# A change to a kernel

A Trainium2 kernel in raw Bass for eight cores. Each change is traced through the code before it is run; then its result is given, and at the end why.

## The inputs

From the reference program:

~~~python
D_MODEL = 1024
BATCH = 8
SEQ = 2048
DEPTH = 4
DEC_BATCH = 128
DEC_SEQ = 1
PAST_LEN = 16384
PAGE_SIZE = 128
CONV_WIDTH = D_MODEL // 2
CONV_HEADS = 8
CONV_K = 3
SSM_WIDTH = D_MODEL // 2
SSM_GROUP = 16
SSM_GROUPS = SSM_WIDTH // SSM_GROUP
SSM_STATE = 64
_FF_RAW = (8 * D_MODEL + 2) // 3
D_FF = ((_FF_RAW + 255) // 256) * 256
N_IN = 3 * CONV_WIDTH + SSM_WIDTH + 2 * D_MODEL
RMS_EPS = 1e-6
DT_MIN = 1e-3
DT_MAX = 1e-1
kernel_name = "gated_conv_s5_hybrid_step"
def setup_inputs(seed: int = 0) -> dict:
    key = jax.random.key(seed)
    ks = jax.random.split(key, 32)
    f32 = jnp.float32
    nrm = lambda k, s, sc: jax.random.normal(k, s, f32) * sc
    lam_im_base = jnp.pi * jnp.arange(SSM_STATE, dtype=f32)
    return {
        "x_prompt": nrm(ks[0], (BATCH, SEQ, D_MODEL), 1.0),
        "x_sample": nrm(ks[1], (DEC_BATCH, DEC_SEQ, D_MODEL), 1.0),
        "state_conv": nrm(ks[2], (DEPTH, DEC_BATCH, CONV_K - 1, CONV_WIDTH), 1.0),
        "state_ssm_re": nrm(ks[3], (DEPTH, DEC_BATCH, SSM_GROUPS, SSM_STATE), 0.5),
        "state_ssm_im": nrm(ks[4], (DEPTH, DEC_BATCH, SSM_GROUPS, SSM_STATE), 0.5),
        "norm1_g": 1.0 + nrm(ks[5], (DEPTH, D_MODEL), 0.02),
        "w_in": nrm(ks[6], (DEPTH, D_MODEL, N_IN), D_MODEL ** -0.5),
        "conv_w": nrm(ks[7], (DEPTH, CONV_K, CONV_WIDTH), CONV_K ** -0.5),
        "conv_b": nrm(ks[8], (DEPTH, CONV_WIDTH), 0.01),
        "ssm_lam_re": -0.5 + nrm(ks[9], (DEPTH, SSM_GROUPS, SSM_STATE), 0.01),
        "ssm_lam_im": lam_im_base + nrm(ks[10], (DEPTH, SSM_GROUPS, SSM_STATE), 0.01),
        "ssm_log_dt": jax.random.uniform(ks[11], (DEPTH, SSM_GROUPS), f32,
                                         math.log(DT_MIN), math.log(DT_MAX)),
        "ssm_b_re": nrm(ks[12], (DEPTH, SSM_GROUPS, SSM_STATE, SSM_GROUP), (2 * SSM_GROUP) ** -0.5),
        "ssm_b_im": nrm(ks[13], (DEPTH, SSM_GROUPS, SSM_STATE, SSM_GROUP), (2 * SSM_GROUP) ** -0.5),
        "ssm_c_re": nrm(ks[14], (DEPTH, SSM_GROUPS, SSM_GROUP, SSM_STATE), SSM_STATE ** -0.5),
        "ssm_c_im": nrm(ks[15], (DEPTH, SSM_GROUPS, SSM_GROUP, SSM_STATE), SSM_STATE ** -0.5),
        "ssm_d": nrm(ks[16], (DEPTH, SSM_WIDTH), 1.0),
        "w_glu": nrm(ks[17], (DEPTH, SSM_WIDTH, SSM_WIDTH), SSM_WIDTH ** -0.5),
        "b_glu": nrm(ks[18], (DEPTH, SSM_WIDTH), 0.01),
        "w_branch": nrm(ks[19], (DEPTH, CONV_WIDTH + SSM_WIDTH, D_MODEL), (D_MODEL // 2) ** -0.5),
        "w_out": nrm(ks[20], (DEPTH, D_MODEL, D_MODEL), (2 * DEPTH * D_MODEL) ** -0.5),
        "norm2_g": 1.0 + nrm(ks[21], (DEPTH, D_MODEL), 0.02),
        "w_gate_up": nrm(ks[22], (DEPTH, D_MODEL, 2 * D_FF), D_MODEL ** -0.5),
        "w_down": nrm(ks[23], (DEPTH, D_FF, D_MODEL), (2 * DEPTH * D_FF) ** -0.5),
        "final_g": 1.0 + nrm(ks[24], (D_MODEL,), 0.02),
    }
~~~

## The kernel

This version passes the check below. Parts that the changes do not touch are left out, as marked.

~~~python
import math
from contextlib import ExitStack
import numpy as np
import concourse.bass as bass
import concourse.mybir as mybir
from concourse.bass_utils import run_bass_kernel_spmd
F32 = mybir.dt.float32
BF16 = mybir.dt.bfloat16
ALU = mybir.AluOpType
AF = mybir.ActivationFunctionType
D = 1024
DEPTH = 4
NS = 16
# ... lines 14 to 62 left out
KINDS = ("proj", "ssm", "sum", "kfp", "par",
         "ut", "vcp", "acc", "ys", "gate", "sig", "silu", "sq", "rstd", "wbf", "bxb", "caf", "kfa", "sstb", "pex",
         "v", "cin", "tap", "ya", "h", "x", "utg", "m", "g", "hbf", "scan", "tw", "cm", "kfd", "fgx", "snew", "pv",
         "msk", "vs", "dd", "snc", "yb", "ysc")
# ... lines 67 to 76 left out
    def wait_ge(self, kind, *key):
        if self.counting:
            return
        v = self.counts.at[(kind,) + key]
        if self.seen.get(kind, 0) < v:
            self.seen[kind] = v
            self.eng.wait_ge(self.counts.sems[kind], v)
# ... lines 84 to 86 left out
    def wait_ge(self, sem, v):
        return self
# ... lines 89 to 112 left out
def build():
    nc = bass.Bass("TRN2", target_bir_lowering=False, dynamic_dma_scratch_size=4096)
    def din(name, shape):
        return nc.dram_tensor(name, list(shape), F32, kind="ExternalInput").ap()
    def dout(name, shape):
        return nc.dram_tensor(name, list(shape), F32, kind="ExternalOutput").ap()
    xp = din("xp", [2, 128, 8, 1024])
    xs = din("xs", [128, 8, NS])
    sst_in = din("sst", [DEPTH, 128, 2, 16, NS])
    scv_in = din("scv", [DEPTH, 128, 2, 4, NS])
    wseq = din("wseq", [DEPTH, 128, WLEN])
    pt_in = din("pt", [128, NPT])
    lam_in = din("lam", [128, 3, 64])
    bst_in = din("bst", [DEPTH, 128, 2, 256])
    bch_in = din("bch", [DEPTH, 4, 32, 512])
    c_in = din("cst", [DEPTH, 128, 2, 256])
    yp = dout("yp", [2, 128, 8, 1024])
    ysm = dout("ysm", [128, 8, NS])
    pconv_o = dout("pconv", [128, DEPTH, 2, 4])
    hc_o = dout("hc", [128, DEPTH, 2, 16])
    sconv_o = dout("sconv_o", [DEPTH, 128, 2, 4, NS])
    ssn_o = dout("ssn_o", [DEPTH, 128, 2, 16, NS])
    chd = nc.dram_tensor("chd", [5, DEPTH, 4, 2, 2, 4, 64], F32, kind="Internal").ap()
    kept = {"w": (8192, BF16), "c": (9216, BF16), "k": (4096, BF16), "t": (4096, F32)}
    kept = {z: nc.dram_tensor("kept_" + z, [DEPTH, 128, n], dt, kind="Internal").ap() for z, (n, dt) in kept.items()}
    es = ExitStack()
    def sb(name, shape, dt=F32):
        return es.enter_context(nc.sbuf_tensor(name, list(shape), dt))
    X = sb("X", [128, 8, NCOL])
    H = sb("H", [128, 8, NCOL], BF16)
    R = sb("R", [128, 16, NCOL], BF16)
    RING = sb("RING", [128, NSLOT, 2048], BF16)
    SCR = sb("SCR", [128, NSCR, 520])
    CIN0 = sb("CIN", [128, 256 + NCOL])
    TW = sb("TW", [128, 2, 16, 128])
    GS = sb("GS", [128, 2, 4, 128])
    HB2 = sb("HBF", [128, 2, 1032], BF16)
    HBF = HB2[:].rearrange("p h (r q k) -> p h r q k", r=2, q=4)
    V = sb("V", [128, 16, 2, 128], BF16)
    VS = sb("VS", [128, 16, NS], BF16)
    WBF = sb("WBF", [128, 2, 2, 16, 128], BF16)
    CAF = sb("CAF", [128, 2, 16, 9, 32], BF16)
    KF = sb("KF", [128, 16, 256], BF16)
    BXB = sb("BXB", [128, 2, 16, 32], BF16)
    PRS = sb("PRS", [128, 5, 512])
    AB = sb("AB", [128, 7, 64])
    HC = sb("HC", [128, DEPTH, 2, 16])
    CONVST = sb("CONVST", [128, DEPTH, 2, 4])
    PT = sb("PT", [128, NPT])
    IDF = sb("IDF", [128, 128])
    ID32 = sb("ID32", [128, 32])
    ONESB = sb("ONESB", [128, 128], BF16)
    MG2 = sb("MG2", [128, 2])
    EPSC = sb("EPSC", [128, 3])
    SST = sb("SST", [128, 2, 16, NS])
    SSTB = sb("SSTB", [128, 2, 16, NS], BF16)
    SNEW = sb("SNEW", [128, 2, 16, NS])
    SCV = sb("SCV", [128, 2, 4, NS])
    CINS = sb("CINS", [128, 4, NS])
    PS = es.enter_context(nc.psum_tensor("ps", [128, 8, 512], F32))
    CH = R[:, 0:2, :].rearrange("p a b -> p (a b)").bitcast(F32)[:, 0:640].rearrange("p (z c) -> p z c", z=10)
    TP = WBF[0:64].rearrange("p a b q c -> p (a b q c)").bitcast(F32)[:, 0:1280].rearrange("p (z c) -> p z c", z=10)
    CIN1 = R[:, 12:16, :].rearrange("p a b -> p (a b)").bitcast(F32)[:, 0:256 + NCOL]
    CINB = (CIN0[:], CIN1)
    CINF = R[:, 12:16, :].rearrange("p a b -> p (a b)").bitcast(F32)[:, 0:2048]
    VF = V[:].rearrange("p q h k -> p (q h k)").bitcast(F32).rearrange("p (f x) -> p f x", f=4)
    HF = [HB2[:, hb, :].bitcast(F32)[:, 0:512] for hb in range(2)]
    PW = (CIN0[:, 0:512], CIN0[:, 512:1024], CINF[:, 0:512], CINF[:, 512:1024])
    PA = (HF[0], HF[1], CINF[:, 1024:1536], CINF[:, 1536:2048])
    def rf32(a, b, n):
        return R[:, a:b, :].rearrange("p a b -> p (a b)").bitcast(F32)[:, 0:n]
    def table_inputs(it):
        if it:
            return [VF[:, f, :] for f in range(4)], PW, PA
        return ([rf32(4, 8, 2048)[:, 512 * f:512 * f + 512] for f in range(4)], [rf32(8, 12, 2048)[:, 512 * f:512 * f + 512] for f in range(4)],
                (HF[0], HF[1], rf32(2, 3, 512), rf32(3, 4, 512)))
    dma_kinds = ([f"w{i}" for i in range(NSLOT)] + [f"lx{b}{k}" for b in range(3) for k in range(2)]
                 + ["lxs", "lam", "pt", "bst", "cst", "sst", "scv",
                    "chd", "yst", "ystb", "scs0", "scs1", "ssn", "out"]
                 + [f"{k}{z}" for k in ("keep", "back") for z in "wckt"]
                 + [f"{k}{f}" for k in ("pbt", "pw", "pa4") for f in range(4)])
    sems = {k: es.enter_context(nc.semaphore(f"s_{k}")) for k in KINDS}
    sems.update({k: es.enter_context(nc.semaphore(f"d_{k}")) for k in dma_kinds})
    counts = Counts(sems)
    mark = counts.mark
    state = {"counting": True}
    BANK = {}
    SLOT = {}
    UNIT_END = {}
    def bc(ap, dims, off=0):
        return bass.AP(ap.tensor, ap.offset + off, [list(ap.ap[0])] + [list(x) for x in dims])
    def pcol(name, idx):
        r = PTB[name] + idx
        return PT[:, r:r + 1]
    def half_of(it):
        return it // DEPTH, it % DEPTH
    def blocks(it):
        return BLOCKS[it // DEPTH]
    def has_s(it):
        return it // DEPTH == SAMPLE_HALF
    def x_loaded(W, half, b, c0, n, kt):
        W.wait_ge(f"lx{b}{kt // 4}", half)
        if c0 + n > 1024:
            W.wait_ge("lxs", half)
    WBG = WBF[:].rearrange("p a b q c -> p (a b q c)").bitcast(F32)
    def gate_at(it, j, b, n):
        if it // DEPTH == 0:
            i = (2 * j + b) % 8
            if i < 4:
                return [("wbg", 2 * i + g, WBG[:, 1024 * i + 512 * g:1024 * i + 512 * g + n]) for g in range(2)]
            i -= 4
        else:
            i = (3 * j + b) % 9
            if i < 5:
                return [("wbg", 2 * i + g, WBG[:, 768 * i + 384 * g:768 * i + 384 * g + n]) for g in range(2)]
            i -= 5
        return [("scr", 2 * i + g, SCR[:, 2 * i + g, 0:n]) for g in range(2)]
    def kf_bank(it, r):
        return 7 if it else 4 + r % 4
    def wide(i, c0, n):
        return bc(SCR[:, i, 0:1], [[1, n]], c0)
    TWF = TW[:].rearrange("p r q k -> p (r q k)")
    def sig_at(it, b, mo, n):
        k = 4 * b + mo if it // DEPTH == 0 else (4 * b + mo) % 10
        w = 512 if it // DEPTH == 0 else 384
        return k, TWF[:, w * k:w * k + n]
    def x_before(it, which, kt, b):
        if which == "n2":
            return ("x", it, "wo", kt, b)
        if which == "n1" and it % DEPTH == 0:
            return None
        return ("x", it - 1 if which == "n1" else it, "fd1", kt, b)
    TAILJ = (4, 5, 6, 7)
    def tensor(e):
        W = Waits(e, counts, state["counting"])
        rel = {}
        st = {"u": 0, "banks": list(range(8)), "i": 0}
        def take(b):
            if b in rel:
                W.wait_ge(*rel[b])
            return b
        def ring():
            st["i"] = (st["i"] + 1) % len(st["banks"])
            return take(st["banks"][st["i"]])
        def unit(tag):
            i = st["u"]
            ui = i % NU
            assert UNITS[ui][0] == tag, (tag, UNITS[ui])
            st["u"] = i + 1
            slot = i % NSLOT
# ... lines 263 to 297 left out
        def kf_taps(it, r):
            bk = take(kf_bank(it, r))
            W.wait_ge("caf", it, 7, 1)
# ... lines 301 to 309 left out
            rel[bk] = ("kfd", it, r)
        H8 = [(k, k) for k in range(8)]
        def state_in(it, f):
            for bk in (0, 1):
                take(bk)
            if it < DEPTH:
                for hs in range(2):
                    W.wait_ge("wbf", it, 3, hs, 1)
# ... lines 318 to 330 left out
        def state_out(it, f):
# ... lines 332 to 334 left out
            if it < DEPTH:
                W.wait_ge("kfd", it, 7)
# ... lines 337 to 344 left out
            if it < DEPTH:
                W.wait_ge("caf", it, 8, 1)
# ... lines 347 to 558 left out
        def parameters():
            for z in range(10):
# ... lines 561 to 563 left out
                W.wait_ge("pv", "z")
                ins = e.matmul(PS[0:64, bk, 128 * (z % 4):128 * (z % 4) + 128], lhsT=CH[:, z, :], rhs=IDF[:], start=True, stop=True)
                rel[bk] = ("pv", "tp")
            ins.then_inc(*mark("par"))
        W.wait_ge("msk", "aff")
# ... lines 569 to 573 left out
        for it in range(NIT):
# ... lines 575 to 588 left out
    def scalar(e):
        W = Waits(e, counts, state["counting"])
# ... lines 591 to 599 left out
        def norm(it, which, n_id, b, c0, n):
            W.wait_ge("msk", "id")
# ... lines 602 to 623 left out
        def inputs(it):
            if it:
                W.wait_ge("keepw", it - 1)
            for f in range(4):
                for hs in (1, 0):
                    for g2 in range(2):
                        yield ("cm", it, "w", f, hs)
                        W.wait_ge("cm", it, "w", f, hs)
                        src = table_inputs(it)[0 if hs else 1][f]
                        act(WBF[:, hs, :, 4 * f:4 * f + 4, 64 * g2:64 * g2 + 64], src.rearrange("p (z q x) -> p z q x", z=2, q=4), AF.Copy,
                            scale=MG2[:, g2:g2 + 1]).then_inc(*mark("wbf", it, f, hs, g2))
        def outputs_begin(it):
            if it:
                W.wait_ge("keepc", it - 1)
            for g2 in range(2):
                h = slice(64 * g2, 64 * g2 + 64)
                yield ("cm", it, "bx")
                W.wait_ge("cm", it, "bx")
                act(BXB[h, :, :, 16 * g2:16 * g2 + 16], PQ[1][h], AF.Copy).then_inc(*mark("bxb", it, g2))
            yield from outputs(it, 0, 0)
        def outputs(it, m0, m1):
            for m in range(m0, m1 + 1):
                src = STC if m == 0 else PQ[1 + m % 2]
                for g2 in range(2):
                    h = slice(64 * g2, 64 * g2 + 64)
                    yield ("cm", it, "c", m)
                    W.wait_ge("cm", it, "c", m)
                    act(CAF[h, :, :, m, 16 * g2:16 * g2 + 16], src[h], AF.Copy).then_inc(*mark("caf", it, m, g2))
        def tables(it):
            yield from inputs(it)
            yield from outputs_begin(it)
            yield from outputs(it, 1, 8)
        def run(g):
            for _ in g:
                pass
        def kf_taps(it, r):
            if it:
                W.wait_ge("keepk", it - 1)
            W.wait_ge("kfp", it, r)
            act(KF[:, 2 * r:2 * r + 2, 128:256], PS[:, kf_bank(it, r), :].rearrange("p (q c) -> p q c", q=2)[:, :, 128:256], AF.Copy).then_inc(*mark("kfa", it, r, 3))
            for s4 in range(3):
                h = slice(32 * s4, 32 * s4 + 32)
                act(KF[h, 2 * r:2 * r + 2, 32 * s4 + 32:128], PS[h, kf_bank(it, r), :].rearrange("p (q c) -> p q c", q=2)[:, :, 32 * s4 + 32:128],
                    AF.Copy).then_inc(*mark("kfa", it, r, s4))
        def mixer(it):
            half, l = half_of(it)
            blks = blocks(it)
            nb = len(blks)
            if has_s(it):
                W.wait_ge("sst", l)
                act(SSTB[:], SST[:], AF.Copy).then_inc(*mark("sstb", it))
            def v_copy(f, b, c0, n):
                if b == 0:
                    slot(2 * (f % 2), ("cin", it, f, nb - 1), it, "v", f)
                    slot(2 * (f % 2) + 1, ("cin", it, f, nb - 1), it, "v+", f)
                W.wait_ge("proj", it, "v", f, b)
                act(wide(2 * (f % 2), c0, n), PS[:, BANK[it, "v", f, b], 0:n], AF.Copy).then_inc(*mark("vcp", it, f, b))
            def u_copy(f):
                if it:
                    W.wait_ge("ssm", it - 1, 3, "y", 1)
                for i in range(2):
                    W.wait_ge("proj", it, "u", f, i)
                    q = 4 * f + 2 * i
                    act(V[:, q:q + 2, :, :].rearrange("p q h k -> p (q h k)"), PS[:, BANK[it, "u", f, i], :], AF.Copy).then_inc(*mark("ut", it, f, i))
                if has_s(it):
                    W.wait_ge("proj", it, "us", f)
                    if it % DEPTH:
                        W.wait_ge("ssm", it - 1, "sy")
                    for rg in range(4):
                        act(VS[96:128, 4 * f + rg, :], PS[32 * rg:32 * rg + 32, BANK[it, "us", f], 0:NS], AF.Copy).then_inc(*mark("vs", it, f, rg))
            def taps_begin(f):
                i = 4 + 2 * (f % 2)
                slot(i, ("ya", it, f, nb - 1), it, "acc", f)
                slot(i + 1, ("ya", it, f, nb - 1), it, "acc+", f)
                ncol = 1040 if has_s(it) else 1024
                for b in range(nb):
                    W.wait_ge("cin", it, f, b)
                act(wide(i, 0, ncol), CINB[f % 2][:, 256:256 + ncol], AF.Identity, scale=pcol("cw", l * 12 + 8 + f),
                    bias=pcol("cb", l * 4 + f)).then_inc(*mark("acc", it, f))
            def gelu(f):
                if f > 1:
                    for bi in range(2):
                        W.wait_ge("ssm", it, f, "y", bi)
                        act(R[:, UT + f, 512 * bi:512 * bi + 512], PS[:, 2 + bi, :], AF.Gelu).then_inc(*mark("yb", it, f, bi))
                    return
                for rg in range(4):
                    W.wait_ge("ssm", it, f, "y", rg // 2)
                    for s4 in range(4):
                        src = PS[32 * s4:32 * s4 + 32, 2 + rg // 2, 256 * (rg % 2):256 * (rg % 2) + 256].rearrange("p (h k) -> p h k", h=2)
                        dst = bc(R[32 * rg:32 * rg + 32, YS + f, 128 * s4:128 * s4 + 1], [[512, 2], [1, 128]])
                        act(dst, src, AF.Gelu).then_inc(*mark("ys", it, f, rg, s4))
            def gate(j, b, c0, n):
                if j == 0:
                    W.wait_ge("ssm", it, 3, "b")
                    if it < DEPTH:
                        W.wait_ge("keepw", it)
                for (name, (kind, i, at), g) in zip(("ga", "gs"), gate_at(it, j, b, n), range(2)):
                    slot((kind, i) if kind == "wbg" else i, ("m", it, j, b), it, name, j, b)
                    W.wait_ge("proj", it, name, j, b)
                    act(at, PS[:, BANK[it, name, j, b], 0:n], AF.Sigmoid).then_inc(*mark("gate", it, j, b, g))
            for b, (c0, n) in enumerate(blks):
                v_copy(0, b, c0, n)
                v_copy(1, b, c0, n)
# ... lines 727 to 733 stand in the diff
                v_copy(2, b, c0, n)
            taps_begin(2)
            for b, (c0, n) in enumerate(blks):
                v_copy(3, b, c0, n)
            if it:
                gelu(0)
            taps_begin(3)
# ... lines 741 to 751 stand in the diff
                W.wait_ge("ssm", it, "sb")
                if l:
                    W.wait_ge("ssn", it - 1)
                act(SNEW[:].rearrange("p r q t -> p (r q t)"), PS[:, BANK[it, "sb"], :], AF.Copy).then_inc(*mark("snc", it))
                W.wait_ge("ssm", it, "sy")
                for rg in range(4):
                    act(R[32 * rg:32 * rg + 32, YS:YS + 4, 1024:1024 + NS],
                        PS[96:128, BANK[it, "sy"], 0:16 * NS].rearrange("p (f r t) -> p r f t", f=4, r=4)[:, rg], AF.Gelu).then_inc(*mark("ys", it, "s", rg))
            ahead = [(j, b) for j in range(8) for b in range(nb)][:8 if nb == 2 else 9]
            for i, (j, b) in enumerate(ahead):
                gate(j, b, *blks[b])
                if i == nb - 1:
                    gelu(2)
                if i == 2 * nb - 1:
                    gelu(3)
            W.wait_ge("scan", it, 3, "end")
            if it < DEPTH:
                W.wait_ge("keept", it)
            for b, (c0, n) in enumerate(blks):
                for mo in range(4):
                    k, at = sig_at(it, b, mo, n)
                    slot(("tw", k), ("utg", it, b, mo), it, "sig", b, mo)
                    W.wait_ge("proj", it, "glu", b, mo)
                    act(at, PS[:, BANK[it, "glu", b, mo], 0:n], AF.Sigmoid, bias=pcol("bg", l * 4 + mo), scale=1.0).then_inc(*mark("sig", it, b, mo))
            for j, b in [(j, b) for j in range(8) for b in range(nb)][len(ahead):]:
                gate(j, b, *blks[b])
        def ffn(it):
            blks = blocks(it)
            nb = len(blks)
            st = {"k": 0, "step": 0}
            g = tables(it + 1) if it + 1 < DEPTH else None
            nxt = next(g) if g is not None else None
            def step():
                nonlocal nxt
                st["step"] += 1
                for _ in range(2):
                    if nxt is not None and STEP.get(nxt, 999) < st["step"] - 1:
                        nxt = next(g, None)
            def silu(t, b, c0, n):
                i = slot(st["k"] % 5 + 3, ("g", it, t, b), it, "silu", t, b)
                st["k"] += 1
                W.wait_ge("proj", it, "g", t, b)
                act(SCR[:, i, 0:n], PS[:, BANK[it, "g", t, b], 0:n], AF.Silu).then_inc(*mark("silu", it, t, b))
            for pi, (t0, nt) in enumerate(FFN_PASSES):
                k0 = 0
                if pi == 0:
                    for b, (c0, n) in enumerate(blks):
                        for t in range(2):
                            silu(t, b, c0, n)
                    for b, (c0, n) in enumerate(blks):
                        silu(2, b, c0, n)
                    k0 = 3
                for t in range(t0 + k0, t0 + nt):
                    for b, (c0, n) in enumerate(blks):
                        silu(t, b, c0, n)
                        step()
                if pi == 1:
                    while nxt is not None:
                        nxt = next(g, None)
                for j in range(8 if pi == 0 else 4):
                    for b in range(nb):
                        if pi == 0:
                            step()
                        elif nb * j + b < 8 and it + 1 < DEPTH:
                            kf_taps(it + 1, nb * j + b)
        def parameters():
            v = PRS[:].rearrange("p a b -> p (a b)")
            def col(z):
                return v[:, 64 * z:64 * z + 64]
            W.wait_ge("msk", "id")
            W.wait_ge("pv", "in")
            act(col(3), col(2), AF.Exp).then_inc(*mark("pex", "dt"))
            W.wait_ge("pv", "th")
# ... lines 825 to 831 left out
        for it in range(NIT):
# ... lines 833 to 845 left out
    def vector(e):
        W = Waits(e, counts, state["counting"])
# ... lines 848 to 857 left out
        def norm(it, which, n_id, b, c0, n, kts=range(8)):
# ... lines 859 to 886 left out
            yield
            e.tensor_copy(TW[:, 1, :, 0:1], AB[:, 5, q0:q0 + 16].rearrange("p (q o) -> p q o", o=1)).then_inc(*own())
            done()
            n_ = 1
            tb = PRS[:].rearrange("p a b -> p (a b)")
            while n_ < 128:
                z1 = tb[:, 0:16 * n_].rearrange("p (q k) -> p q k", q=16)
                z2 = tb[:, 1024:1024 + 16 * n_].rearrange("p (q k) -> p q k", q=16)
                ar_, ai_ = TW[:, 0, :, 0:n_], TW[:, 1, :, 0:n_]
                br_ = bc(TW[:, 0, :, n_ - 1:n_], [[128, 16], [0, n_]])
                bi_ = bc(TW[:, 1, :, n_ - 1:n_], [[128, 16], [0, n_]])
                yield
                tt(z1, ar_, br_, ALU.mult).then_inc(*own())
                yield
                tt(z2, ai_, bi_, ALU.mult).then_inc(*own())
                yield
                done()
                tt(TW[:, 0, :, n_:2 * n_], z1, z2, ALU.subtract).then_inc(*own())
                done()
                yield
                tt(z1, ar_, bi_, ALU.mult).then_inc(*own())
                yield
                tt(z2, ai_, br_, ALU.mult).then_inc(*own())
                yield
                done()
                tt(TW[:, 1, :, n_:2 * n_], z1, z2, ALU.add).then_inc(*(own() if n_ < 64 else mark("tw", it)))
                done()
                if n_ == 64:
                    W.wait_ge("tw", it)
                n_ *= 2
            yield
        def cmul(it, out, s, mr, mi, *name):
            P, Q = PQ[3], PQ[4]
            yield
            tt(P, s, mr, ALU.mult).then_inc(*own())
            yield
            tt(Q, bass.AP(s.tensor, s.offset + 256, [list(s.ap[0]), [-256, 2], [1, 256]]), mi, ALU.mult).then_inc(*own())
            yield
            done()
            tt(out[:, 0, :], P[:, 0, :], Q[:, 0, :], ALU.subtract).then_inc(*own())
            yield
            tt(out[:, 1, :], P[:, 1, :], Q[:, 1, :], ALU.add).then_inc(*mark("cm", it, *name))
            STEP["cm", it, *name] = st["step"]
            W.wait_ge("cm", it, *name)
        def inputs(it):
            for f in range(4):
                B_, P_, A_ = (t[f] for t in table_inputs(it))
                pb, pw = (t.rearrange("p (z x) -> p z x", z=2) for t in (B_, P_))
                W.wait_ge(f"pbt{f}", it)
                W.wait_ge(f"pw{f}", it)
                yield from cmul(it, pb, pb, bc(P_, [[0, 2], [1, 256]]), bc(P_, [[0, 2], [1, 256]], 256), "w", f, 1)
                W.wait_ge(f"pa4{f}", it)
                yield from cmul(it, pw, pb, bc(A_, [[0, 2], [1, 256]]), bc(A_, [[0, 2], [1, 256]], 256), "w", f, 0)
        def v4(t):
            return t.rearrange("p z (q c) -> p z q c", q=16)
        def cmul_s(it, out, s, zr, zi, conj, *name):
            P, Q = PQ[3], PQ[4]
            q0 = 16 * (it % DEPTH)
            def cmr(z):
                return bc(AB[:, z, q0:q0 + 16], [[0, 2], [1, 16], [0, 16]])
            yield
            tt(v4(P), v4(s), cmr(zr), ALU.mult).then_inc(*own())
            yield
            sw = bass.AP(s.tensor, s.offset + 256, [list(s.ap[0]), [-256, 2], [16, 16], [1, 16]])
            tt(v4(Q), sw, cmr(zi), ALU.mult).then_inc(*own())
            yield
            done()
            tt(out[:, 0, :], P[:, 0, :], Q[:, 0, :], ALU.add if conj else ALU.subtract).then_inc(*own())
            yield
            tt(out[:, 1, :], P[:, 1, :], Q[:, 1, :], ALU.subtract if conj else ALU.add).then_inc(*mark("cm", it, *name))
            STEP["cm", it, *name] = st["step"]
# ... lines 958 to 971 stand in the diff
                    W.wait_ge("bxb", it, 1)
                if m > 2:
                    W.wait_ge("caf", it, m - 2, 1)
                yield from cmul_s(it, PQ[1 + m % 2], STC if m == 1 else PQ[1 + (m - 1) % 2], 0, 1, True, "c", m)
        def skips(it):
            yield
            done()
            r0 = PTB["d"] + 16 * (it % DEPTH)
            tt(PRS[:, 3, :].rearrange("p (q c) -> p q c", q=16), bc(ID32[:, 0:1], [[0, 16], [1, 32]]), bc(PT[:, r0:r0 + 1], [[1, 16], [0, 32]]),
               ALU.mult).then_inc(*mark("dd", it))
        def tables(it):
            yield from turns(it)
            yield from inputs(it)
            yield from outputs_begin(it)
            yield from outputs(it, 1, 8)
            yield from skips(it)
        def run(g):
            for _ in g:
                pass
        def kf_skip(it, r):
            W.wait_ge("dd", it)
            W.wait_ge("kfa", it, r, 2)
            for s4 in range(4):
                h = slice(32 * s4, 32 * s4 + 32)
                m = mark("kfd", it, r) if s4 == 3 else own()
                tt(KF[h, 2 * r:2 * r + 2, 32 * s4:32 * s4 + 32], PS[h, kf_bank(it, r), :].rearrange("p (q c) -> p q c", q=2)[:, :, 32 * s4:32 * s4 + 32],
                   PRS[h, 3, :].rearrange("p (q c) -> p q c", q=16)[:, 2 * r:2 * r + 2, :], ALU.add).then_inc(*m)
        def mixer(it):
            half, l = half_of(it)
            blks = blocks(it)
            nb = len(blks)
            sample = has_s(it)
            def cin(f):
                for b, (c0, n) in enumerate(blks):
                    cin1(f, b, c0, n)
            def cin1(f, b, c0, n):
                W.wait_ge("proj", it, "c", f, b)
                W.wait_ge("vcp", it, f, b)
                if f > 1 or it:
                    before = (it, f - 2) if f > 1 else (it - 1, f + 2)
                    W.wait_ge("acc", *before)
                    W.wait_ge("tap", *before)
                tt(CINB[f % 2][:, 256 + c0:256 + c0 + n], PS[:, BANK[it, "c", f, b], 0:n], wide(2 * (f % 2), c0, n), ALU.mult).then_inc(*mark("cin", it, f, b))
            def taps(f):
                CB = CINB[f % 2]
                w0, w1 = pcol("cw", l * 12 + f), pcol("cw", l * 12 + 4 + f)
                acc = wide(4 + 2 * (f % 2), 0, NCOL)
                def row(a):
                    return CB[:, 128 * a:128 * a + 256].rearrange("p (r k) -> p r k", r=2)
                W.wait_ge("cin", it, f, nb - 1)
                e.tensor_copy(row(0)[:, :, 1:128], row(8)[:, :, 0:127]).then_inc(*own())
                e.tensor_copy(row(0)[:, :, 0:1], CONVST[:, l, :, f:f + 1]).then_inc(*own())
                done()
                e.tensor_copy(CONVST[:, l, :, f:f + 1], row(8)[:, :, 127:128]).then_inc(*own())
                W.wait_ge("acc", it, f)
                stt(acc[:, 0:1024], CB[:, 128:1152], w1, acc[:, 0:1024], ALU.mult, ALU.add).then_inc(*own())
                done()
                if sample:
                    sa = acc[:, 1024:1040]
                    if f == 0 and it % DEPTH:
                        W.wait_ge("scs1", it - 1)
                    e.tensor_copy(CINS[:, f, :], CB[:, 1280:1296]).then_inc(*mark("tap", it, f, "s"))
                    W.wait_ge("scv", l)
                    stt(sa, SCV[:, 1, f, :], w1, sa, ALU.mult, ALU.add).then_inc(*own())
                    done()
                    stt(sa, SCV[:, 0, f, :], w0, sa, ALU.mult, ALU.add).then_inc(*own())
                stt(acc[:, 0:1024], CB[:, 0:1024], w0, acc[:, 0:1024], ALU.mult, ALU.add).then_inc(*mark("tap", it, f))
            def ya(f):
                acc = wide(4 + 2 * (f % 2), 0, NCOL)
                done()
                W.wait_ge("tap", it, f)
# ... lines 1043 to 1045 left out
            def scan(f):
# ... lines 1047 to 1060 left out
                if f == 0:
                    if it < DEPTH:
                        W.wait_ge("kfd", it, 7)
                else:
                    W.wait_ge("scan", it, f - 1, "end")
                tt(v1, psg, Cb, ALU.mult).then_inc(*mark("scan", it, f, "v1"))
                tt(v2, psx, Sb, ALU.mult).then_inc(*mark("scan", it, f, "v2"))
                W.wait_ge("scan", it, f, "v2")
                tt(GS[:, 0], v1[:, 0], v2[:, 0], ALU.add).then_inc(*mark("scan", it, f, "g0"))
                tt(GS[:, 1], v1[:, 1], v2[:, 1], ALU.subtract).then_inc(*mark("scan", it, f, "g1"))
            def scan_rest(f):
                hb = f % 2
                qs = slice(4 * f, 4 * f + 4)
                if f > 1:
                    W.wait_ge("ssm", it, f - 2, "y", 1)
                e.tensor_copy(HBF[:, hb, :, :, 0:1], HC[:, l, :, qs].rearrange("p r (q o) -> p r q o", o=1)).then_inc(*own())
                W.wait_ge("scan", it, f, "g1")
                for ri in range(2):
                    for q in range(4):
                        e.tensor_tensor_scan(
                            out=GS[:, ri, q, :], data0=bc(AB[:, 6, 16 * l + 4 * f + q:16 * l + 4 * f + q + 1], [[0, 128]]), data1=GS[:, ri, q, :],
                            initial=HC[:, l, ri, 4 * f + q:4 * f + q + 1], op0=ALU.mult, op1=ALU.add).then_inc(*own())
            def scan_end(f):
                hb = f % 2
                qs = slice(4 * f, 4 * f + 4)
                v1 = PRS[:, 0:2, :].rearrange("p r (q k) -> p r q k", q=4)
                v2 = PRS[:, 2:4, :].rearrange("p r (q k) -> p r q k", q=4)
                Cb = bc(TW[:, 0, qs, :], [[0, 2], [128, 4], [1, 128]])
                Sb = bc(TW[:, 1, qs, :], [[0, 2], [128, 4], [1, 128]])
                g0 = GS[:, 0, 0, 0:1]
                gx = bass.AP(g0.tensor, g0.offset + 512, [list(g0.ap[0]), [-512, 2], [128, 4], [1, 128]])
                done()
                tt(v1, GS[:, :, :, :], Cb, ALU.mult).then_inc(*own())
                tt(v2, gx, Sb, ALU.mult).then_inc(*own())
                done()
                tt(HBF[:, hb, 0, :, 1:129], v1[:, 0], v2[:, 0], ALU.subtract).then_inc(*mark("hbf", it, f, 0))
                tt(HBF[:, hb, 1, :, 1:129], v1[:, 1], v2[:, 1], ALU.add).then_inc(*mark("hbf", it, f, 1))
                def o1(t):
                    return t[:, :, 127]
                tt(HC[:, l, 0, qs], o1(v1[:, 0]), o1(v2[:, 0]), ALU.subtract).then_inc(*own())
                tt(HC[:, l, 1, qs], o1(v1[:, 1]), o1(v2[:, 1]), ALU.add).then_inc(*mark("scan", it, f, "end"))
            def gather(f):
                W.wait_ge("yb", it, f, 1)
                for rg in range(4):
                    for s4 in range(4):
                        src = R[32 * s4:32 * s4 + 32, UT + f, 256 * rg:256 * rg + 256].rearrange("p (h k) -> p h k", h=2)
                        dst = bc(R[32 * rg:32 * rg + 32, YS + f, 128 * s4:128 * s4 + 1], [[512, 2], [1, 128]])
                        e.tensor_copy(dst, src).then_inc(*mark("ysc", it, f, 4 * rg + s4))
            def sample_ssm():
                ar = bc(AB[:, 0, 16 * l:16 * l + 16], [[1, 16], [0, NS]])
                ai = bc(AB[:, 1, 16 * l:16 * l + 16], [[1, 16], [0, NS]])
                t1 = PRS[:, 0, 0:256].rearrange("p (q t) -> p q t", t=NS)
                t2 = PRS[:, 0, 256:512].rearrange("p (q t) -> p q t", t=NS)
                W.wait_ge("sst", l)
                W.wait_ge("scan", it, 3, "end")
                W.wait_ge("snc", it)
                for ri in range(2):
                    tt(t1, SST[:, ri], ar, ALU.mult).then_inc(*own())
                    tt(t2, SST[:, 1 - ri], ai, ALU.mult).then_inc(*own())
                    done()
                    tt(SNEW[:, ri], SNEW[:, ri], t1, ALU.add).then_inc(*own())
                    done()
                    tt(SNEW[:, ri], SNEW[:, ri], t2, ALU.subtract if ri == 0 else ALU.add).then_inc(*(mark("snew", it) if ri else own()))
                    if ri == 0:
                        done()
            def merge(j, b, c0, n):
                (_, _, ga), (_, _, gs) = gate_at(it, j, b, n)
                W.wait_ge("gate", it, j, b, 1)
                W.wait_ge("proj", it, "oa", j, b)
                tt(ga, ga, PS[:, BANK[it, "oa", j, b], 0:n], ALU.mult).then_inc(*mark("m", it, j, b, "a"))
                W.wait_ge("proj", it, "ob", j, b)
                tt(gs, gs, PS[:, BANK[it, "ob", j, b], 0:n], ALU.mult).then_inc(*mark("m", it, j, b, "b"))
                W.wait_ge("m", it, j, b, "b")
                tt(R[:, MT[j], c0:c0 + n], ga, gs, ALU.add).then_inc(*mark("m", it, j, b))
            for b, (c0, n) in enumerate(blks):
                cin1(0, b, c0, n)
                cin1(1, b, c0, n)
# ... lines 1138 to 1158 stand in the diff
                    scan_end(f)
            else:
                taps(1)
                scan(0)
                scan_rest(0)
                ya(0)
                scan_end(0)
                ya(1)
                scan(1)
                scan_rest(1)
                cin(2)
                taps(2)
                scan_end(1)
                cin(3)
                scan(2)
                scan_rest(2)
                taps(3)
                ya(2)
                ya(3)
                scan_end(2)
                scan(3)
                scan_rest(3)
                scan_end(3)
            gather(2)
            gather(3)
            if sample:
                sample_ssm()
            for b, (c0, n) in enumerate(blks):
                for mo in range(4):
                    W.wait_ge(*(("ys", it, mo, 3, 3) if mo < 2 else ("ysc", it, mo, 15)))
                    if c0 + n > 1024:
                        W.wait_ge("ys", it, "s", 3)
                    W.wait_ge("sig", it, b, mo)
                    tt(R[:, UT + mo, c0:c0 + n], R[:, YS + mo, c0:c0 + n], sig_at(it, b, mo, n)[1], ALU.mult).then_inc(*mark("utg", it, b, mo))
            for j in range(8):
                for b, (c0, n) in enumerate(blks):
                    merge(j, b, c0, n)
        def tail(it, what, which, n_it, n_id):
            blks = blocks(it)
            nb = len(blks)
            for b, (c0, n) in enumerate(blks):
                for j in TAILJ[:2]:
                    add_x(it, what, j, b, c0, n)
                if b == 0:
                    for j in TAILJ[2:]:
                        add_x(it, what, j, b, c0, n)
                else:
                    pc0, pn = blks[b - 1]
                    norm(n_it, which, n_id, b - 1, pc0, pn, range(0, 2))
                    add_x(it, what, TAILJ[2], b, c0, n)
                    norm(n_it, which, n_id, b - 1, pc0, pn, range(2, 4))
                    add_x(it, what, TAILJ[3], b, c0, n)
                    norm(n_it, which, n_id, b - 1, pc0, pn, range(4, 8))
            if which != "n2":
                norm(n_it, which, n_id, nb - 1, *blks[nb - 1])
        def ffn(it):
            blks = blocks(it)
            nb = len(blks)
            st["step"] = 0
            g = tables(it + 1) if it + 1 < DEPTH else None
            def step(n):
                st["step"] += 1
                if g is not None:
                    for _ in range(n):
                        next(g, None)
            def glu(t, t0, b, c0, n):
                i = SLOT[it, "silu", t, b]
                W.wait_ge("silu", it, t, b)
                W.wait_ge("proj", it, "up", t, b)
                tt(R[:, t - t0, c0:c0 + n], SCR[:, i, 0:n], PS[:, BANK[it, "up", t, b], 0:n], ALU.mult).then_inc(*mark("g", it, t, b))
            for pi, (t0, nt) in enumerate(FFN_PASSES):
# ... lines 1230 to 1253 left out
        def parameters():
# ... lines 1255 to 1263 left out
            e.tensor_copy(v[:, 0:192], AB[:, 4:7, :].rearrange("p a b -> p (a b)")).then_inc(*mark("pv", "in"))
            W.wait_ge("pv", "in")
            W.wait_ge("pex", "dt")
            tt(a, lr, dt, ALU.mult).then_inc(*own())
            tt(th, li, dt, ALU.mult).then_inc(*mark("pv", "th"))
# ... lines 1269 to 1319 left out
            e.tensor_copy(col(19), CH[:, 9, :]).then_inc(*mark("pv", "z"))
# ... lines 1321 to 1324 left out
            e.tensor_copy(TP[:, 8:10, :], PS[0:64, 7, 0:256].rearrange("p (z c) -> p z c", z=2)).then_inc(*mark("pv", "tp"))
# ... lines 1326 to 1328 left out
        W.wait_ge("msk")
        e.tensor_reduce(out=MG2[:], in_=IDF[:].rearrange("p (r g c) -> p g r c", r=4, g=2), axis=mybir.AxisListType.XY, op=ALU.add).then_inc(*own())
        e.tensor_reduce(out=ID32[:], in_=IDF[:].rearrange("p (r c) -> p c r", r=4), axis=mybir.AxisListType.X, op=ALU.add).then_inc(*mark("pv", "mg"))
        norm(0, "n1", 0, 1, *blocks(0)[1])
        for it in range(NIT):
# ... lines 1334 to 1349 left out
    def gpsimd(e):
        W = Waits(e, counts, state["counting"])
# ... lines 1352 to 1359 left out
        e.memset(IDF[:], 0.0).then_inc(*mark("msk", "id"))
        W.wait_ge("msk", "id")
        e.affine_select(out=IDF[:], in_=IDF[:], pattern=[[-1, 128]], compare_op=ALU.not_equal, fill=1.0, base=0, channel_multiplier=1).then_inc(*mark("msk", "aff"))
# ... lines 1363 to 1369 left out
        e.memset(KF[:], 0.0).then_inc(*mark("msk"))
# ... lines 1371 to 1373 left out
    def sync(e):
        W = Waits(e, counts, state["counting"])
# ... lines 1376 to 1408 left out
        def keep(it):
            W.wait_ge("tw", it)
            e.dma_start(out=kept["t"][it], in_=tiles["t"]).then_inc(*mark("keept", it, by=16))
            W.wait_ge("wbf", it, 3, 0, 1)
            e.dma_start(out=kept["w"][it], in_=tiles["w"]).then_inc(*mark("keepw", it, by=16))
            W.wait_ge("caf", it, 8, 1)
            e.dma_start(out=kept["c"][it], in_=tiles["c"]).then_inc(*mark("keepc", it, by=16))
            W.wait_ge("kfa", it, 7, 2)
            W.wait_ge("kfd", it, 7)
# ... lines 1418 to 1435 left out
        def sample_in(it):
# ... lines 1437 to 1442 left out
            e.dma_start(out=SST[:], in_=sst_in[l]).then_inc(*mark("sst", l, by=16))
# ... lines 1444 to 1446 left out
        def sample_out(it):
# ... lines 1448 to 1451 left out
            e.dma_start(out=ssn_o[l], in_=SNEW[:]).then_inc(*mark("ssn", it, by=16))
# ... lines 1453 to 1456 left out
        W.wait_ge("pv", "tp")
# ... lines 1458 to 1464 left out
        for it in range(NIT):
# ... lines 1466 to 1569 left out
~~~

## The check

Each version is built for the chip and then run in the instruction-level simulator with its race detector on. The run must end, and the outputs must be finite and agree with the reference within bounds. A version can fail by a data race, a semaphore race, a deadlock, NaN or inf, wrong values, a read of memory that it has not written, or a refusal by the build. The simulator fills memory that was never written with NaN and refuses most reads of bytes that still belong to an earlier tile.

## Change 1, to the kernel above

~~~diff
--- before.py
+++ after.py
@@ -727,7 +727,14 @@
             taps_begin(0)
             u_copy(0)
             taps_begin(1)
+            if it == 0:
+                W.wait_ge("msk")
+                W.wait_ge("pv", "mg")
+                run(outputs_begin(0))
+                run(outputs(0, 1, 1))
             u_copy(1)
+            if it == 0:
+                run(outputs(0, 2, 8))
             u_copy(2)
             u_copy(3)
             for b, (c0, n) in enumerate(blks):
@@ -741,11 +748,9 @@
             if it:
                 gelu(1)
             else:
-                W.wait_ge("msk")
-                W.wait_ge("pv", "mg")
-                run(tables(0))
                 for r in range(8):
                     kf_taps(0, r)
+                run(inputs(0))
                 gelu(0)
                 gelu(1)
             if has_s(it):
@@ -958,14 +963,12 @@
             W.wait_ge("cm", it, *name)
         def outputs_begin(it):
             W.wait_ge("bst", it)
-            W.wait_ge("wbf", it, 2, 0, 1)
             yield from cmul_s(it, PQ[1], STB, 2, 3, False, "bx")
             yield
             W.wait_ge("cst", it)
             e.tensor_scalar(out=STC[:, 1, :], in0=STC[:, 1, :], scalar1=-1.0, scalar2=None, op0=ALU.mult, op1=ALU.bypass).then_inc(*mark("cm", it, "c", 0))
             STEP["cm", it, "c", 0] = st["step"]
             W.wait_ge("cm", it, "c", 0)
-            W.wait_ge("wbf", it, 3, 0, 1)
         def outputs(it, m0, m1):
             for m in range(m0, m1 + 1):
                 if m == 2:
@@ -1138,21 +1141,22 @@
             taps(0)
             if it == 0:
                 taps(1)
+                run(outputs_begin(0))
+                run(outputs(0, 1, 8))
                 ya(0)
                 ya(1)
+                W.wait_ge("caf", 0, 8, 1)
                 run(turns(0))
                 cin(2)
                 taps(2)
                 cin(3)
                 taps(3)
-                run(inputs(0))
                 ya(2)
                 ya(3)
-                run(outputs_begin(0))
-                run(outputs(0, 1, 8))
                 run(skips(0))
                 for r in range(8):
                     kf_skip(0, r)
+                run(inputs(0))
                 for f in range(4):
                     scan(f)
                     scan_rest(f)
~~~

### Trace

1. The hunks in order.
 - Scalar, it 0: `outputs_begin(0)` and `outputs(0, 1, 1)` move ahead of `u_copy(1)`, and `outputs(0, 2, 8)` follows it (BXB, CAF).
 - Scalar: `run(tables(0))` goes; the eight `kf_taps(0, r)` now precede `inputs(0)` (WBF).
 - Vector `outputs_begin`: two `wbf` waits go, for every `it`.
 - Vector, it 0: the outputs come before `ya(0)`; a `caf` 8 wait precedes `turns(0)`; `inputs(0)` moves from before `ya(2)` to after `kf_skip`.

2. Could the early outputs stall scalar against vector? Scalar waits for `cm` "bx" after `taps_begin(1)`, which gives `acc` 1, needed by vector's `taps(1)`. Vector m=3 needs `caf` 1, already issued by `outputs(0, 1, 1)`. m=4 needs `caf` 2, issued after `u_copy(1)`, which waits on `proj` u 1. m=8 needs `caf` 6. Scalar asks for u 1 before the v 2 group, and vector's cin 0 and 1 are already past. Scalar's `taps_begin(2)` needs `ya` 0, which vector issues after the outputs. No cycle shows here.

3. Does `turns(0)` overwrite a row that scalar still reads? It writes `tb` over PRS rows 0 to 3. `W.wait_ge("caf", 0, 8, 1)` is scalar's last output copy, so that closes.

4. Does tensor ask for `wbf` before the kernel taps? Scalar now issues `kf_taps(0, r)`, waiting on `kfp`, before `inputs(0)`. Tensor's `kf_taps` needs only `caf` 7, but `state_in` needs `wbf` 3. If tensor issued `state_in` first, this would be a cycle. Tensor's call order is left out, so no claim is made.

5. The removed `wbf` waits: `bxb` and `caf` still guard the ping-pong rows of PQ. The placement of STB, STC and PQ is left out, so what else those waits protected is not settled.

6. Do the table inputs survive until the moved `inputs(0)`? For it 0, `table_inputs` gives B in R rows 4 to 7, PW in rows 8 to 11, and PA as `(HF[0], HF[1], rf32(2, 3, 512), rf32(3, 4, 512))`. So PA[2] is R row 2 and PA[3] is R row 3. Formerly vector ran `inputs(0)`, with its waits on `pa42` and `pa43`, before `ya(2)` and `ya(3)`. Now both ya calls run first.

7. Where does ya write? Lines 1043 to 1045 are left out, but the layout narrows it. If its four outputs are four consecutive rows of R, like `YS + f` and `UT + f`, the groups are 0-3, 4-7, 8-11 and 12-15. Rows 12-15 are `CIN1`, rewritten by cin(3) after ya(0) and ya(1). Rows 4-11 hold B and PW, and the passing order ran ya(0) and ya(1) before `inputs(0)`, so that placement would already have destroyed B or PW. Only rows 0-3 fit: ya(0) and ya(1) land on CH, dead by then, and ya(2) and ya(3) on PA[2] and PA[3].

8. Consequence: `ya(2)` overwrites R row 2 with no earlier vector wait on `pa42`. The only printed wait is `W.wait_ge(f"pa4{f}", it)` inside `inputs`, now later. The DMA write and the vector write of one row are unordered. Even if the DMA has landed first, `cmul` for f=2, hs=0 reads convolution output as A. That is a race, with wrong values behind it.

9. Is there also a hazard from `kf_skip` into `inputs(0)`? `kf_skip` reads `PRS[h, 3, :]`; its last op marks `kfd` 7. The next vector ops are waits on `pbt0` and `pw0`, then `tt(P, s, mr, ALU.mult)` with P = PQ[3]. PQ's definition is left out; five rows of [2, 256] match PRS [128, 5, 512], which makes PQ[3] PRS row 3. `scan(0)` guards just this reuse with `W.wait_ge("kfd", it, 7)`, and `sample_ssm` and `turns` put `done()` before their own rewrites. Here no wait on `kfd` or `own` stands between read and write. The Trainium skill's Vector engine page describes a drain between ops but says it is not a visibility fence; it does not settle how a checker treats this write after read. It is a second possible race.

10. Does `skips(0)` itself hold? It follows `turns(0)`, opens with `done()`, and nothing writes PRS row 3 before `kf_skip`. That closes.

11. Ranking: the reuse of R rows 2 and 3 by ya before the `pa4` waits comes first, resting on the inferred row placement. The unguarded PRS row 3 rewrite comes second. Wrong values would follow from the first if no race were flagged. A tensor-order deadlock remains possible but unseen. The forecast is a data race.

Verdict before the run: it fails with a data race (chance of passing: 10 in 100).

### Result

The version failed with a data race.

~~~text
RaceCondition: Single-core race (core 0)
WRITE(R) without proper synchronization with prior op WRITE(R) that updates d_pa42 to 16, but this WRITE only waited on d_pa42 >= 0. The prior op is SDMA packets on HWDGE queue of SP (qSPDynamicHW) engines 0,1 (#51 on engine 0).
Prior Instruction I-41165 :  SP DMACopy out=[dt.float32@R_set+1040:[[8320, 32], [1, 1], [1, 512]]] in=[dt.float32@chd_set+67584:[[512, 2], [0, 16], [1, 512]]] queue=qSPDynamicHW mode=Copy oob_is_err=True cce_op=AluOpType.bypass single_packet=False ant_dge_precooked=False  update:S[d_pa42]+=16
Current Instruction I-33078 : DVE TensorTensor out=[dt.bfloat16@R_set+2080:[[16640, 128], [1, 512]]] in=[dt.float32@SCR_set+2080:[[4160, 128], [1, 512]], dt.float32@ps_set+2560:[[4096, 128], [1, 512]]] op=AluOpType.mult  update:S[s_ya]++1
~~~

## Trying a fix

Step 8 found it: `ya(2)` writes `R` element 2080, row 2; the DMA updating `d_pa42` fills float32 element 1040, the same bytes. The moved `run(inputs(0))` set it off. Returning it before `ya(2)` supplies wait and reads, and also clears step 9's reuse through `done()` in `skips`.

~~~diff
--- before.py
+++ after.py
@@ -1152,4 +1152,5 @@
                 cin(3)
                 taps(3)
+                run(inputs(0))
                 ya(2)
                 ya(3)
@@ -1157,5 +1158,4 @@
                 for r in range(8):
                     kf_skip(0, r)
-                run(inputs(0))
                 for f in range(4):
                     scan(f)
~~~

Vector's `inputs(0)` waits for the table DMAs, consumes PA rows 2 and 3, and needs nothing from scalar, so the early outputs and scalar's kernel taps stay. `skips(0)` then opens with `done()`. No count or space changes. What remains is the left-out tensor order: a `state_in` issued before the kernel taps would deadlock on `wbf`. The removed `wbf` waits might also uncover a later race. A pass is more likely than not. Chance of passing: 73 in 100.

The patched version passed the check.

The run confirms the cause and shows that the left-out tensor order does not deadlock here; the patched version was not run on a chip. The patch cures the fault: A is read before `ya(2)` and `ya(3)` write. It gives up one part of the change, since vector's `kf_skip` calls again stand behind `inputs(0)`. The try named the wrong guard for step 9's reuse: `done()` in `skips` stands before `kf_skip` reads PRS row 3, so it cannot order a rewrite that comes after that read. The patch removes that reuse by placing `inputs(0)` ahead of `kf_skip`; no run tested this alone.

## Why change 1 failed

The rule is on the Trainium skill's DMA page: only the full completion count shows that the data landed. Before the change, the `pa4` waits inside `inputs(0)` and the reads that follow them stood ahead of `ya(2)` and `ya(3)`.

On a chip, wrong values would follow: in program order `inputs(0)` would read A after `ya` had overwritten it, or a late DMA would spoil the convolution output (not run).

The trace in hindsight. Steps 6 to 8 decided it. One detail of step 7 is off: `CIN1` is 256 + 1040 = 1296 float32 values, which fill rows 12 and 13 and 512 columns of row 14, not all of rows 12-15; the step's conclusion does not depend on it. Step 7 had to infer the rows, because lines 1043 to 1045 are left out. The message settles row 2 for the reported write; row 3 stays inferred. Step 4's claim that tensor's `kf_taps` needs only `caf` 7 is too strong: `take(kf_bank(it, r))` comes first and can wait for the bank's release, and lines 301 to 309 are left out. Steps 4 and 5 left tensor's call order and the PQ placement open. The patched version keeps scalar's new order, with the kernel taps before `inputs(0)`, and still leaves out the two `wbf` waits, so neither fails the check. Step 9's second possible race, the rewrite of PRS row 3 after `kf_skip`, was not reported. In the patched version `inputs(0)` no longer follows `kf_skip`, and `scan(0)` waits for `kfd` 7 before its own writes; whether the checker would have flagged the moved order is not run.

To carry over. When a block that waits for DMA-filled scratch is moved later, check every write now ahead of it for the same rows, because the moved waits may have been the only order between the DMA and those writes.
